# A change to a kernel

A Trainium2 kernel in raw Bass. Each change is traced through the code before it is run; then its result is given, and at the end why.

## The inputs

From the reference program:

~~~python
D_MODEL = 1024
BATCH = 1
SEQ = 1024
DEPTH = 1
CHUNK = 64
N_MEM = 256
RMS_EPS = 1e-6
ATT_HEADS = 16
ATT_KV_HEADS = 2
ATT_HEAD_DIM = 64
ATT_GROUP = ATT_HEADS // ATT_KV_HEADS
ATT_DIM = ATT_HEADS * ATT_HEAD_DIM
KV_DIM = ATT_KV_HEADS * ATT_HEAD_DIM
ATT_WINDOW = 128
WIN_CHUNKS = ATT_WINDOW // CHUNK
BAND = WIN_CHUNKS * CHUNK
NEG_INF = -1e30
RWKV_HEAD = 64
RWKV_HEADS = D_MODEL // RWKV_HEAD
RWKV_DIM = RWKV_HEADS * RWKV_HEAD
LORA_W = 64
LORA_A = 64
LORA_G = 128
RWKV_SHIFT_SIZES = (RWKV_DIM, RWKV_DIM, RWKV_DIM, LORA_W, LORA_A, LORA_G)
RWKV_SHIFT_DIM = 3 * RWKV_DIM + LORA_W + LORA_A + LORA_G
GN_EPS = 64e-5
IN_SIZES = (ATT_DIM, KV_DIM, KV_DIM, RWKV_SHIFT_DIM, D_MODEL, D_MODEL)
D_IN = ATT_DIM + 2 * KV_DIM + RWKV_SHIFT_DIM + 2 * D_MODEL
X_HEADS = 4
X_HEAD_DIM = D_MODEL // X_HEADS
D_FF = 2816
kernel_name = 'hybrid_swa_sinks_rwkv7_macaron_block'
~~~

The reference program's inputs, by name, type and shape:

~~~text
x: float32 [1, 1024, 1024]
mem: float32 [1, 256, 1024]
ffn1_norm: float32 [1, 1024]
ffn1_w_gate: float32 [1, 1024, 2816]
ffn1_w_up: float32 [1, 1024, 2816]
ffn1_w_down: float32 [1, 2816, 1024]
mix_norm: float32 [1, 1024]
w_in: float32 [1, 1024, 6656]
attn_sinks: float32 [1, 16]
rwkv_mu: float32 [1, 3328]
rwkv_w0: float32 [1, 1024]
rwkv_w2: float32 [1, 64, 1024]
rwkv_a0: float32 [1, 1024]
rwkv_a2: float32 [1, 64, 1024]
rwkv_g2: float32 [1, 128, 1024]
rwkv_k_k: float32 [1, 1024]
rwkv_k_a: float32 [1, 1024]
rwkv_r_k: float32 [1, 16, 64]
rwkv_ln_w: float32 [1, 1024]
rwkv_ln_b: float32 [1, 1024]
w_out: float32 [1, 1024, 1024]
cross_norm: float32 [1, 1024]
mem_norm: float32 [1, 1024]
w_cq: float32 [1, 1024, 1024]
w_ckv: float32 [1, 1024, 2048]
w_co: float32 [1, 1024, 1024]
ffn2_norm: float32 [1, 1024]
ffn2_w_gate: float32 [1, 1024, 2816]
ffn2_w_up: float32 [1, 1024, 2816]
ffn2_w_down: float32 [1, 2816, 1024]
final_norm: float32 [1024]
~~~

## The kernel

This version passes the check below. Parts that the changes do not touch are left out, as marked.

~~~python
import concourse.bass as bass
from concourse import mybir
from contextlib import ExitStack
import numpy as np
F32 = mybir.dt.float32
F32R = mybir.dt.float32r
ACT = mybir.ActivationFunctionType
ALU = mybir.AluOpType
AX = mybir.AxisListType
ds = bass.ds
P = 128
SBUF_WORDS = 53200
BASE_WORDS = 10116
D = 1024
KT = D // P
T = 1024
HALF = 512
NF = 2816 // P
CH = 64
NC = HALF // CH
PAIRS = 8
# ... lines 22 to 34 left out
    row, col = np.arange(P)[:, None], np.arange(P)[None, :]
# ... lines 36 to 48 left out
    where, at = {}, 0
# ... lines 50 to 53 left out
def build(nc, d, out, x_spill, m_spill, h_spill, a_spill):
    table, where = constants()
    ctx = ExitStack()
    with ctx:
        def sem(name):
            return ctx.enter_context(nc.semaphore(name))
# ... lines 60 to 63 left out
        bank = ctx.enter_context(nc.psum_tensor("bank", [P, 8, 512], F32))
# ... lines 65 to 91 left out
        def open_work(scope):
            work[0] = scope.enter_context(nc.sbuf_tensor(f"work{len(opened)}", [P, SBUF_WORDS - BASE], F32))
# ... lines 94 to 137 left out
        class Norm:
# ... lines 139 to 203 left out
            def dve(self, dve, squared_before=False, ready=None):
# ... lines 205 to 208 left out
                V.tensor_scalar(sums_in[:, 0:nb], bank[:, 6, 0:2 * nb].rearrange("p (a b) -> p a b", b=2), 1.0 / D,
                                RMS_EPS, ALU.mult, ALU.add).then_inc(self.averaged, 1)
# ... lines 211 to 237 left out
        def ffn(done, w_gate, w_up, w_down, norm_name):
# ... lines 239 to 246 left out
            def two_parts(name, *dims):
                return [scope.enter_context(nc.sbuf_tensor(f"{name}_{part}{done}", [P, *dims], F32R))
                        for part in ("high", "low")]
            work[0] = scope.enter_context(nc.sbuf_tensor(f"ffn_work{done}", [P, raw_words + 2 * T // 2 + post_words],
# ... lines 251 to 263 left out
            A_BANK, B_BANK, C_BANK = (0, 1), (2, 3), (4, 5)
# ... lines 265 to 302 left out
            with nc.Block() as block:
# ... lines 304 to 367 left out
                def _(pe):
                    mm = nc.tensor.matmul
# ... lines 370 to 517 left out
                def _(dve):
# ... lines 519 to 547 left out
                    def add(g, m):
                        first, bk, k = {0: (0, C_BANK, 1), 1: (4, B_BANK, 3), 2: (2, B_BANK, 6)}[m]
                        for e in range(2):
                            dve.wait_ge(s_prod, products_done(PRODUCTS * g + k, e))
                            dve.wait_ge(s_copied, 6 * g + {0: 0, 1: 4, 2: 2}[m] + e + 1)
                            V.tensor_tensor(post[first + e], bank[:, bk[e], :], post[first + e],
                                            ALU.add).then_inc(s_added, 1)
# ... lines 555 to 608 left out
                    def add_down(n):
                        if n == 0:
                            dve.wait_ge(s_back, 16)
                        for o in range(KT):
                            xs = xT[:, o, n * HALF:(n + 1) * HALF]
                            dve.wait_ge(s_down, KT * n + o + 1)
                            V.scalar_tensor_tensor(out=xs, in0=bank[:, BANK_OF[o], :], scalar=0.5, in1=xs,
                                                   op0=ALU.mult, op1=ALU.add).then_inc(s_out, 1)
# ... lines 617 to 643 left out
        THREE = ((0, 0), (0, 1), (1, 0))
        PARTS = ("high", "low")
# ... lines 646 to 649 left out
        hA = [scope.enter_context(nc.sbuf_tensor(f"mix_h_{part}", [P, KT, HALF], F32R)) for part in PARTS]
        pw = [scope.enter_context(nc.sbuf_tensor(f"mix_panel_{part}", [P, 2, KT, P], F32R)) for part in PARTS]
# ... lines 652 to 656 left out
        def shared():
# ... lines 658 to 674 left out
            with nc.Block() as block:
# ... lines 676 to 712 left out
                def _(pe):
                    nrm.pe(pe)
                    for j in range(5):
# ... lines 716 to 718 left out
                        for kt in range(KT):
                            if j == 0:
                                nrm.wait(pe, kt)
                            for n in range(2):
                                for wp, hp in THREE:
                                    last = nc.tensor.matmul(bank[:, 2 * (j % 3) + n, :], pw[wp][:, j % 2, kt],
                                                            h[hp][n][:, kt], start=kt + wp + hp == 0,
                                                            stop=kt == KT - 1 and wp == 1)
# ... lines 727 to 736 left out
                def _(act):
                    def round_panel(j):
                        act.wait_ge(s_pan[j % 3], loaded(j))
                        if j >= 2:
                            act.wait_ge(s_ready, j - 1)
                        nc.scalar.activation(pw[0][:, j % 2], panel[j % 3], ACT.Copy).then_inc(s_phigh, 1)
                    def first_panels(kt):
                        if 3 <= kt < 5:
                            round_panel(kt - 3)
                    nrm.act(act, None, first_panels)
                    dst = [kd[:, 0, CH:], kd[:, 1, CH:], vT[:, CH:], raw[:, 0, 1:], raw[:, 1, 1:]]
                    for j in range(5):
                        act.wait_ge(s_ready, j + 1)
                        if j + 2 < 5:
                            round_panel(j + 2)
# ... lines 752 to 759 left out
                def _(dve):
                    nrm.dve(dve)
                    dve.wait_ge(s_pad, 3)
                    for j, dst in enumerate([uT, ugT]):
# ... lines 764 to 766 left out
                        nc.vector.scalar_tensor_tensor(out=dst[:], in0=diff[:], scalar=par_u[:, j:j + 1],
                                                       in1=raw[:, j, 1:T + 1], op0=ALU.mult,
                                                       op1=ALU.add).then_inc(s_mix, 1)
# ... lines 770 to 776 left out
                    nc.vector.tensor_scalar(ugT[:], ugT[:], 0.5, 0.5, ALU.mult, ALU.add).then_inc(s_u, 1)
# ... lines 778 to 780 left out
        def mixer():
# ... lines 782 to 784 left out
            ITER = 2 * PAIRS
            PROJ = ["k", "r", "v", "q", "ga", "gb"]
            NP = len(PROJ)
            UNITS = ITER * NP
            raw = [a(KT, P) for _ in range(2)]
            prob, prob_t = a(NC, P), a(NC, P)
            base, before = ([a(NC, P) for _ in range(2)] for _ in range(2))
            assert a.at == KT * T
            scaled = a2(NC, 2, CH)
            g_out, oa, bonus = ([a2(HALF) for _ in range(2)] for _ in range(3))
            ar = [a2(NC, 3, CH) for _ in range(2)]
            zraw, zsave = a2(3, HALF + 1), a2(3, PAIRS)
# ... lines 797 to 802 left out
            b_tok, k_tok, v_tok = ([a2(NC, CH) for _ in range(2)] for _ in range(3))
            state = a2(PAIRS, 2, CH)
# ... lines 805 to 808 left out
            mx, es, den = a2(NC), a2(NC), a2(NC)
            root_in, root, minus_half = a2(4, 2), a2(4, 2), a2(4, 2)
            half = a2(3, PAIRS)
# ... lines 812 to 814 left out
            def by_chunk(t):
                return t.rearrange("p (a b) -> p a b", a=NC)
# ... lines 817 to 819 left out
            x_st, z_st = by_chunk(flat(prob_t)[:, 0:HALF]), by_chunk(work[:, HALF:T])
            pend = [a2(NC) for _ in range(2)]
# ... lines 822 to 824 left out
            def S(name):
                if name not in sems:
                    sems[name] = own.enter_context(nc.semaphore(name))
                return sems[name]
            def hs(t, e):
                return t[e * CH:(e + 1) * CH]
            def over_chunks(m, n=NC):
                return m.unsqueeze(1).broadcast_to([m.shape[0], n, m.shape[1]])
            def two(bk):
                return bank[:, bk:bk + 2, :].rearrange("p a (c b) -> p (a c) b", b=P)
            def one(bk):
                return bank[:, bk, :].rearrange("p (c b) -> p c b", b=CH)
# ... lines 837 to 845 stand in the diff
            s_raw = [sem(f"mix_panel_loaded{j}") for j in range(2)]
            s_lora = sem("lora_panels_loaded")
            s_zero = sem("mix_zeroed")
            s_half = [sem(f"second_half_loaded{kt}") for kt in range(KT)]
# ... lines 850 to 852 left out
            def col(unit):
                return COLS[PROJ[unit % NP]] + (unit // NP % PAIRS) * P
            with nc.Block() as block:
                @block.sync
                def _(sp):
                    def load(unit):
                        if unit >= UNITS:
                            return
                        if unit >= 2:
                            sp.wait_ge(S("panel_low"), unit - 1)
                        sp.dma_start(raw[unit % 2][:], w_in[:, :, col(unit):col(unit) + P]).then_inc(
                            s_raw[unit % 2], 16)
                    def load_lora(i):
                        at = i % PAIRS * P
# ... lines 867 to 871 left out
                    def write_merged(b):
                        sp.wait_ge(S("merged_ready"), b + 1)
                        at = b % PAIRS * T + b // PAIRS * HALF
                        sp.dma_start(m_spill[:, at:at + HALF], mrg[b % 2][:]).then_inc(s_mw[b % 2], 16)
                    def load_second_half():
                        sp.wait_ge(S("proj_ready"), NP * PAIRS)
                        for kt in range(KT):
                            for w in range(2):
                                sp.dma_start(hA[w][:, kt].bitcast(F32),
# ... lines 881 to 884 left out
                    for unit in range(2, NP + 2):
                        load(unit)
                    for i in range(ITER + 2):
                        if i + 1 < ITER:
                            load(NP * (i + 1) + 2)
                            load_lora(i + 1)
                            for j in range(3, NP + 2):
                                load(NP * (i + 1) + j)
                        if i == PAIRS - 2:
# ... lines 894 to 896 left out
                    for j in range(2):
                        sp.wait_ge(s_mw[j], 16 * PAIRS)
                @block.gpsimd
                def _(pool):
                    G = nc.gpsimd
                    def subtract_panel(unit):
                        if unit < UNITS:
                            pool.wait_ge(S("panel_high"), unit + 1)
                            G.tensor_tensor(pw[1][:, unit % 2], raw[unit % 2], pw[0][:, unit % 2].bitcast(F32),
                                            ALU.subtract).then_inc(S("panel_low"), 1)
                    def next_panel(i, j):
                        if i + 1 < ITER:
                            subtract_panel(NP * (i + 1) + j + 2)
                    def prepare(i):
                        p, live, out = i % PAIRS, i < ITER, i > 1
                        if live:
                            pool.wait_ge(S("proj_stored"), NP * i + 3)
                            if i < PAIRS:
# ... lines 915 to 929 left out
                        next_panel(i, 0)
                        if live:
# ... lines 932 to 935 left out
                            G.tensor_tensor(prob[:], prob[:], den.unsqueeze(2).broadcast_to([P, NC, P]),
                                            ALU.mult).then_inc(S("probs_ready"), 1)
                        next_panel(i, 1)
                        if live:
# ... lines 940 to 942 left out
                            G.tensor_tensor(ar[i % 2][:, :, 2, :], over_chunks(c("stack_ident")),
                                            ends.broadcast_to([P, NC, CH]), ALU.mult).then_inc(S("ends_ready"), 1)
                        if out:
                            pool.wait_ge(S("var_stored"), i - 1)
# ... lines 947 to 953 stand in the diff
                        G.tensor_tensor(x_st[:], x_st[:], over_chunks(c("join1")), ALU.mult).then_inc(
                            S("x_joined"), 1)
                        pool.wait_ge(S("x_joined"), i + 1)
                        G.tensor_tensor(x_st[:], x_st[:], over_chunks(c("stack_ident")), ALU.add).then_inc(
# ... lines 958 to 966 left out
                    pool.wait_ge(s_zero, 3)
                    for unit in range(NP + 2):
                        subtract_panel(unit)
                    for i in range(ITER + 2):
# ... lines 971 to 976 stand in the diff
                    def heads(out, lhs, rhs, start=True, stop=True):
# ... lines 978 to 996 stand in the diff
                        window = i // PAIRS * NC
                        first = NP * (i + 1)
                        def seen(name, k=1, j=1):
                            pe.wait_ge(S(name), i * k + j)
                        def seen_out(name, k=1, j=1):
                            pe.wait_ge(S(name), (i - 2) * k + j)
                        if live:
                            pe.wait_ge(S("proj_stored"), NP * i + 4)
                            for n in range(NC):
                                at = (window + n) * CH
# ... lines 1007 to 1018 stand in the diff
                            seen_out("state_ready", NC, NC)
                            mm(bank[:, C, :], c("centre"), y_sb[:], start=True, stop=True).then_inc(
                                S("centred"), 1)
                        if live:
                            seen("kk_squared")
                            seen("lora_stored")
                            for m in range(4):
                                last = mm(bank[:, F1, 2 * m:2 * m + 2], t1[:, m * P:(m + 1) * P],
                                          c("bd_ones")[:, ::CH], start=True, stop=True)
                            last.then_inc(S("kk_summed"), 1)
                            mm(bank[:, F0, :], lora[:, 1, :], ugT[:, tok], start=True,
                               stop=True).then_inc(S("lora_ready"), 1)
                        if more:
                            project(first + 1)
                        if out:
                            seen_out("yc_squared")
                            for m in range(4):
                                last = mm(bank[:, Y, 2 * m:2 * m + 2], ysq[:, m * P:(m + 1) * P],
                                          c("bd_ones")[:, ::CH], start=True, stop=True)
                            last.then_inc(S("var_ready"), 1)
                        if more:
                            project(first + 2)
                        if live:
                            seen("kk_spread")
                            for m in range(4):
                                last = nc.tensor.transpose(bank[:, F1, m * P:(m + 1) * P],
# ... lines 1045 to 1047 left out
                            for m in range(NC):
                                last = nc.tensor.transpose(two(F2)[:, m, :], prob[:, m, :], c("ident"))
                            last.then_inc(S("probs_transposed"), 1)
                        if more:
                            project(first + 3)
# ... lines 1053 to 1058 left out
                        if live:
                            seen("prob_t_stored")
                            seen("rk_ready")
                            mm(bank[:, F2, :], c("bd_ones"), t1[:], start=True, stop=True).then_inc(
                                S("bonus_ready"), 1)
                            seen("g_stored")
                            for n in range(NC):
                                for e in range(2):
                                    last = mm(hs(one(F0), e)[:, n, :], v_win[:, window + n, g * CH:(g + 1) * CH],
                                              prob_t[:, n, e * CH:(e + 1) * CH], start=True, stop=True)
# ... lines 1069 to 1075 stand in the diff
                        cur, old = ar[i % 2], ar[b % 2]
                        base_old, before_old, xt_old = base[b % 2], before[b % 2], xt[b % 2]
                        b_old, k_old, v_old = b_tok[b % 2], k_tok[b % 2], v_tok[b % 2]
                        xt_new = xt[i % 2]
                        def seen(name, k=1, j=1):
                            pe.wait_ge(S(name), i * k + j)
# ... lines 1082 to 1085 left out
                        def scores(bk, lhs, q):
                            for n in range(4 * q, 4 * q + 4):
                                for e in range(2):
                                    last = mm(hs(four(bk), e)[:, n % 4, :], hs(lhs, e)[:, n, :], rows(e, n),
                                              start=True, stop=True)
                            return last
                        def by_heads(bk, lhs, rhs, chunks):
                            for m, n in enumerate(chunks):
                                last = heads(one(bk)[:, m, :], lhs(n), rhs(n))
                            return last
                        def to_other(out, lhs, rhs):
                            for e in range(2):
                                last = mm(hs(out, 1 - e), hs(lhs, e), hs(rhs, e), start=True, stop=True)
                            return last
                        def score_slot(s):
                            every = range(NC)
                            if s == 0:
                                seen("rows_ready", 4, 4)
                                seen("oa_ready")
                                for n in every:
                                    heads(one(F0)[:, n, :], cur[:, n, 0, :], b_ch[:, n, :])
                                    last = to_other(one(F3)[:, n, :], cur[:, n, 0, :], b_ch[:, n, :])
                                last.then_inc(S("n_ready"), 1)
                            elif s == 1:
                                scores(F1, b_ch, 0).then_inc(S("b_scores_ready"), 1)
                            elif s == 2:
                                seen("bonus_used")
                                scores(F2, b_ch, 1).then_inc(S("b_scores_ready"), 1)
# ... lines 1114 to 1126 stand in the diff
                                seen("n_copied")
                                by_heads(F0, lambda n: vm[:, n * CH:(n + 1) * CH], lambda n: c("stack_ident"),
                                         every).then_inc(S("v_tok_ready"), 1)
                            else:
                                seen("base_stored", 2, 1)
                                by_heads(F1, lambda n: k_ch[:, n, :], lambda n: cur[:, n, 2, :],
                                         every).then_inc(S("k_tok_ready"), 1)
                        def level_slot(n, k, beside=None):
                            q = k % 2
                            chunks = range(4 * q, 4 * q + 4)
                            if k < 2:
                                if n == 0:
                                    seen("xt0_ready", 2, q + 1)
                                    if q == 0:
                                        seen("base_stored", 2, 2)
                                    else:
                                        seen("before_stored", 2, 1)
                                else:
                                    seen("n_masked", 4, n)
                                    seen("xt_added", 10, 2 * n - 1 + q)
                                for m, at in enumerate(chunks):
                                    last = to_other(one(ZB[q])[:, m, :], n_st[n % 2][:, at, :], xt_new[:, at, :])
                                    if m == 3:
                                        last.then_inc(S("z_ready"), 1)
                                    if beside and m > 0:
                                        chain_step(*beside, m - 1)
                            else:
# ... lines 1154 to 1175 stand in the diff
                                heads(y, v_old[:, n, :], before_old[:, n, CH:P], stop=False)
                            if part in (None, 1):
                                heads(y, state[:, pb, n % 2, :], old[:, n, 1, :], start=False, stop=False)
                                heads(y, sa, base_old[:, n, CH:P], start=False).then_inc(S("y_ready"), 1)
                        def chain_step(n, k, part=None):
                            if k == 0:
                                if part in (None, 0):
                                    seen_back("state_ready", NC, n)
                                    heads(bank[:, C, 0:CH], before_old[:, n, 0:CH], v_old[:, n, :], stop=False)
                                    heads(bank[:, C, 0:CH], old[:, n, 0, :], state[:, pb, n % 2, :],
# ... lines 1186 to 1188 left out
                            elif k == 1:
                                if part in (None, 0):
                                    seen_back("p1_stored", NC, n + 1)
                                    heads(bank[:, C, CH:2 * CH], xt_old[:, n, :], p1).then_inc(S("sa_ready"), 1)
                            else:
                                if part in (None, 0):
                                    seen_back("sa_stored", NC, n + 1)
                                    heads(bank[:, C, 2 * CH:3 * CH], k_old[:, n, :], v_old[:, n, :], stop=False)
                                if part in (None, 1):
                                    heads(bank[:, C, 2 * CH:3 * CH], b_old[:, n, :], sa, start=False).then_inc(
                                        S("state_sum_ready"), 1)
                        if back:
                            seen_back("xt_added", 10, 10)
                            if i > 1:
# ... lines 1203 to 1216 stand in the diff
                            outputs(NC - 1)
                    pe.wait_ge(s_zero, 3)
                    for unit in range(NP):
                        project(unit)
                    for i in range(ITER + 2):
                        prepare(i)
                        if i <= ITER:
                            solve(i)
                @block.scalar
                def _(act):
                    A = nc.scalar.activation
                    def round_panel(unit):
                        if unit < UNITS:
                            act.wait_ge(s_raw[unit % 2], 16 * (unit // 2 + 1))
                            if unit >= 2:
                                act.wait_ge(S("proj_ready"), unit - 1)
                            A(pw[0][:, unit % 2], raw[unit % 2], ACT.Copy).then_inc(S("panel_high"), 1)
                    def store(unit):
                        i, j = unit // NP, unit % NP
                        src = bank[:, unit % 2, :]
                        act.wait_ge(S("proj_ready"), unit + 1)
                        if j < 3:
                            if i > 0:
                                act.wait_ge(S("mixed"), 3 * i)
                            ins = A(zraw[:, j, 1:1 + HALF], src, ACT.Copy)
                        elif j == 3:
                            if i > 0:
                                act.wait_ge(S("att_scores_ready"), i)
                            ins = A(q_t[:], src, ACT.Copy)
                        else:
                            if i > 0:
                                act.wait_ge(S("oa_ready") if j == 4 else S("g_gated"), i)
                            ins = A((ga_t, gb_t)[j - 4][:], src, ACT.Tanh, scale=0.5)
                        ins.then_inc(S("proj_stored"), 1)
                    def prepare(i):
                        live, out = i < ITER, i > 1
                        p = i % PAIRS
                        def seen(name, k=1, j=1):
                            act.wait_ge(S(name), i * k + j)
                        def seen_out(name, k=1, j=1):
                            act.wait_ge(S(name), (i - 2) * k + j)
                        def next_unit(j):
                            if i + 1 < ITER:
                                store(NP * (i + 1) + j)
                                round_panel(NP * (i + 1) + j + 2)
                        if out:
                            seen_out("y_ready", NC, NC)
                            A(y_sb[:], bank[:, Y, :], ACT.Copy).then_inc(S("y_stored"), 1)
                        if live:
                            seen("lora_ready", 2, 1)
                            A(ld[:], bank[:, F0, :], ACT.Tanh, bias=half[:, 0, p:p + 1],
                              scale=0.5).then_inc(S("decay_tanh"), 1)
                            A(av[:], bank[:, F1, :], ACT.Tanh, bias=half[:, 1, p:p + 1],
# ... lines 1270 to 1281 left out
                        next_unit(0)
                        if live:
# ... lines 1284 to 1290 left out
                        if live:
                            seen("lora_ready", 2, 2)
                            A(g_raw[:], bank[:, F0, :], ACT.Copy, scale=0.5).then_inc(S("g_stored"), 1)
                        next_unit(1)
                        next_unit(2)
                        if live:
                            seen("probs_transposed")
                            A(flat(prob_t), flat(bank[:, F2:F2 + 2, :]), ACT.Copy, scale=0.5).then_inc(
                                S("prob_t_stored"), 1)
                        next_unit(3)
                        if live:
                            seen("bonus_used")
# ... lines 1303 to 1309 stand in the diff
                            act.wait_ge(S(name), i + 1)
                        def seen_back(name, n):
                            act.wait_ge(S(name), b * NC + n + 1)
                        if live:
                            seen("n_ready")
                            A(flat(x_st), bank[:, F3, :], ACT.Copy).then_inc(S("x_copied"), 1)
                            seen("n_stored")
                            A(flat(n_raw), bank[:, F0, :], ACT.Copy).then_inc(S("n_copied"), 1)
                        for s in range(SLOTS):
                            if live and s == 3:
                                seen("b_tok_ready")
                                A(flat(b_tok[i % 2]), bank[:, P1, :], ACT.Copy).then_inc(S("b_tok_stored"), 1)
                            elif live and s == 6:
                                seen("v_tok_ready")
                                A(flat(v_tok[i % 2]), bank[:, F0, :], ACT.Copy).then_inc(S("v_tok_stored"), 1)
# ... lines 1325 to 1332 stand in the diff
                                elif k == 1:
                                    seen_back("sa_ready", n)
                                    A(sa[:], bank[:, C, CH:2 * CH], ACT.Copy).then_inc(S("sa_stored"), 1)
                            if live and s >= SCORES and quarter(s)[1] < 2:
                                n, q = quarter(s)
                                act.wait_ge(S("z_ready"), 10 * i + 2 * n + 1 + q)
                                A(z_st[:, 4 * q:4 * q + 4], one(ZB[q])[:, 0:4], ACT.Copy).then_inc(S("z_stored"), 1)
                    act.wait_ge(s_zero, 3)
                    act.wait_ge(S("halves_ready"), 3)
                    round_panel(0)
                    round_panel(1)
                    for unit in range(NP):
                        store(unit)
                        round_panel(unit + 2)
                    for i in range(ITER + 2):
# ... lines 1348 to 1353 stand in the diff
                    steps = [0]
                    def mark(ins):
                        steps[0] += 1
                        ins.then_inc(S("dve_step"), 1)
                        return steps[0]
                    def after(step):
                        dve.wait_ge(S("dve_step"), step)
                    def prepare(i):
                        live, out = i < ITER, i > 1
                        p, b2 = i % PAIRS, i - 2
                        cur = ar[i % 2]
                        def seen(name, k=1, j=1):
                            dve.wait_ge(S(name), i * k + j)
                        def seen_out(name, k=1, j=1):
                            dve.wait_ge(S(name), b2 * k + j)
                        def mix(j, mu):
                            seen("diff_ready", 3, j + 1)
                            V.scalar_tensor_tensor(out=mixed[j][:], in0=mixed[j][:], scalar=par_of(mu, p),
                                                   in1=zraw[:, j, 1:1 + HALF], op0=ALU.mult,
                                                   op1=ALU.add).then_inc(S("mixed"), 1)
                        def store_var():
                            seen_out("var_ready")
                            V.tensor_scalar(root_in[:], bank[:, Y, 0:8].rearrange("p (a b) -> p a b", a=4),
                                            1.0 / CH, GN_EPS, ALU.mult, ALU.add).then_inc(S("var_stored"), 1)
                        if live:
# ... lines 1379 to 1381 left out
                            made = mark(V.scalar_tensor_tensor(out=prob[:], in0=two(F2), scalar=0.125,
                                                               in1=over_chunks(alibi), op0=ALU.mult, op1=ALU.add))
                            if i < PAIRS:
# ... lines 1385 to 1392 left out
                            V.tensor_tensor(prob[:], prob[:], mx.unsqueeze(2).broadcast_to([P, NC, P]),
                                            ALU.subtract).then_inc(S("att_shifted"), 1)
                            seen("ld_ready")
                            V.tensor_tensor_scan(cum[:], c("keep"), ld[:], 0.0, ALU.mult,
                                                 ALU.add).then_inc(S("cum_ready"), 1)
# ... lines 1398 to 1400 left out
                            made = mark(V.tensor_reduce(den[:], prob[:], AX.X, ALU.add))
# ... lines 1402 to 1409 left out
                            kp_made = mark(V.scalar_tensor_tensor(out=kp[:], in0=t2[:], scalar=1.0, in1=km[:],
                                                                  op0=ALU.add, op1=ALU.mult))
                            seen("kk_summed")
                            V.tensor_scalar(root_in[:], bank[:, F1, 0:8].rearrange("p (a b) -> p a b", a=4), 1e-24,
# ... lines 1414 to 1429 left out
                            kk_made = mark(V.tensor_tensor(kk[:], bank[:, F1, :], kk[:], ALU.mult))
                            after(kk_made)
                            made = mark(V.scalar_tensor_tensor(out=t2[:], in0=av[:], scalar=1.0, in1=kk[:],
                                                               op0=ALU.add, op1=ALU.mult))
# ... lines 1434 to 1440 left out
                        if out:
                            if not live:
# ... lines 1443 to 1446 left out
                        if out:
                            pb = b2 % PAIRS
# ... lines 1449 to 1453 left out
                            made = mark(V.scalar_tensor_tensor(out=yc[:], in0=yc[:], scalar=par_of("ln_w", pb),
                                                               in1=bonus[b2 % 2][:], op0=ALU.mult, op1=ALU.add))
# ... lines 1456 to 1461 left out
                        if live:
# ... lines 1463 to 1465 left out
                            V.scalar_tensor_tensor(out=oa[i % 2][:], in0=ga_t[:], scalar=1.0, in1=bank[:, F0, :],
                                                   op0=ALU.add, op1=ALU.mult).then_inc(S("oa_ready"), 1)
                            dve.wait_ge(S("proj_stored"), NP * i + 6)
                            seen("g_stored")
                            V.scalar_tensor_tensor(out=g_out[i % 2][:], in0=gb_t[:], scalar=1.0, in1=g_raw[:],
                                                   op0=ALU.add, op1=ALU.mult).then_inc(S("g_gated"), 1)
                            seen("bonus_ready")
                            V.tensor_tensor(bonus[i % 2][:], bank[:, F2, :], vm[:], ALU.mult).then_inc(
                                S("bonus_used"), 1)
                    def solve(i):
                        b, live, back = i - 1, i < ITER, 0 < i <= ITER
                        pb = b % PAIRS
                        base_new, before_new, xt_new = base[i % 2], before[i % 2], xt[i % 2]
                        def seen(name, k=1, j=1):
                            dve.wait_ge(S(name), i * k + j)
                        def part(t, q):
                            return t[:, 4 * q:4 * q + 4]
                        def store_base(q):
                            seen("b_scores_ready", 2, q + 1)
                            V.tensor_tensor(part(base_new, q), four((F1, F2)[q]), over_chunks(c("base_upto"), 4),
                                            ALU.mult).then_inc(S("base_stored"), 1)
                            seen("base_stored", 2, q + 1)
                            V.tensor_tensor(part(xt_new, q), part(xt_new, q), over_chunks(c("stack_ident"), 4),
                                            ALU.add).then_inc(S("xt0_ready"), 1)
                        def store_before(q):
                            seen("k_scores_ready", 2, q + 1)
                            V.tensor_tensor(part(before_new, q), four((F3, P0)[q]), over_chunks(c("before_upto"), 4),
                                            ALU.mult).then_inc(S("before_stored"), 1)
# ... lines 1494 to 1512 stand in the diff
                                if s == 0:
                                    seen("n_ready")
                                    V.tensor_tensor(n_st[0][:], one(F0), over_chunks(c("join2")), ALU.mult).then_inc(
                                        S("n_stored"), 1)
                                elif s in (1, 2):
                                    store_base(s - 1)
                                elif s in (4, 5):
# ... lines 1520 to 1527 stand in the diff
                                                       scalar=pend[b % 2][:, n:n + 1], in1=bank[:, C, 2 * CH:3 * CH],
                                                       op0=ALU.mult, op1=ALU.add).then_inc(S("state_ready"), 1)
                    for j, name in enumerate(("w0", "a0", "k_a")):
                        V.tensor_scalar(half[:, j, :], par[:, PAR.index(name), :], 0.5, None,
# ... lines 1532 to 1535 left out
                    for i in range(ITER + 2):
                        prepare(i)
                        if i <= ITER:
# ... lines 1539 to 1587 left out
        def cross():
# ... lines 1589 to 1591 left out
            work[0] = scope.enter_context(nc.sbuf_tensor("cross_work", [P, f32_words], F32))
            def two_parts(name, *dims):
                return [scope.enter_context(nc.sbuf_tensor(f"{name}_{part}", [P, *dims], F32R))
                        for part in ("high", "low")]
            src = two_parts("source", KT, T)
            pw = two_parts("panel", 2, KT, P)
# ... lines 1598 to 1610 left out
            assert max(rm_.at, rc.at, rn.at) <= BASE + f32_words
# ... lines 1612 to 1617 left out
            s_whigh, s_wlow, s_ready = sem("panel_high"), sem("panel_low"), sem("panel_products_ready")
# ... lines 1619 to 1624 left out
            def round_high(act, slot, k, pair):
# ... lines 1626 to 1628 left out
                nc.scalar.activation(pw[0][:, slot], raw[slot][:], ACT.Copy).then_inc(s_whigh, 1)
            def subtract_low(pool, slot, k):
                pool.wait_ge(s_whigh, k + 1)
                nc.gpsimd.tensor_tensor(pw[1][:, slot], raw[slot][:], pw[0][:, slot].bitcast(F32),
# ... lines 1633 to 1640 left out
            THREE = ((0, 0), (0, 1), (1, 0))
# ... lines 1642 to 1717 left out
            def project(done, w):
                k0 = 16 * done
                with nc.Block() as block:
# ... lines 1721 to 1762 left out
                    def _(dve):
                        if not done:
                            dve.wait_ge(s_x, 16)
                        for o in range(KT):
                            dve.wait_ge(s_ready, k0 + o + 1)
                            nc.vector.tensor_tensor(xT[:, o, :], flat(bank[:, 2 * (o % 4):2 * (o % 4) + 2, :]),
                                                    xT[:, o, :], ALU.add).then_inc(s_padd, 1)
# ... lines 1770 to 1780 left out
            with nc.Block() as block:
# ... lines 1782 to 1791 left out
                def _(pe):
                    mm = nc.tensor.matmul
# ... lines 1794 to 1881 left out
                def _(dve):
# ... lines 1883 to 1885 left out
                    with dve.Fori(0, XH) as i:
                        step = [0]
                        def link(ins):
                            step[0] += 1
                            ins.then_inc(s_step, 1)
                            dve.wait_ge(s_step, i * 3 + step[0])
# ... lines 1892 to 1945 left out
~~~

## The check

Each version is built for the chip and then run in the instruction-level simulator with its race detector on. The run must end, and the outputs must be finite and agree with the reference within bounds. A version can fail by a data race, a semaphore race, a deadlock, NaN or inf, wrong values, a read of memory that it has not written, or a refusal by the build. The simulator fills memory that was never written with NaN and refuses most reads of bytes that still belong to an earlier tile.

## Change 1, to the kernel above

~~~diff
--- before.py
+++ after.py
@@ -837,9 +837,10 @@
             def four(bk):
                 return bank[:, bk, :].rearrange("p (c b) -> p c b", b=P)
             P0, P1, F0, F1, F2, F3, C, Y = range(8)
-            ZB, TB, XB = (F2, F3), (P0, P1), (F0, F1)
-            SCORES, CHAIN = 8, 3 * NC
+            ZB, TXB = (F2, F3), (F0, F1)
+            SCORES, FIRST_CHAIN = 8, 4
             SLOTS = SCORES + 4 * len(LEVELS)
+            assert SLOTS == FIRST_CHAIN + 3 * NC
             TERMS = 3 * KT
             def quarter(s):
                 return divmod(s - SCORES, 4)
@@ -947,7 +948,7 @@
                             G.tensor_tensor(root[:], root_in[:], minus_half[:], ALU.pow).then_inc(
                                 S("var_rooted"), 1)
                         next_panel(i, 2)
-                        for j in range(3, NP):
+                        for j in range(3, NP - 1):
                             next_panel(i, j)
                     def solve(i):
                         pool.wait_ge(S("x_copied"), i + 1)
@@ -971,6 +972,7 @@
                         prepare(i)
                         if i < ITER:
                             solve(i)
+                        next_panel(i, NP - 1)
                 @block.tensor
                 def _(pe):
                     mm = nc.tensor.matmul
@@ -978,19 +980,19 @@
                         for e in range(2):
                             last = mm(hs(out, e), hs(lhs, e), hs(rhs, e), start=start, stop=stop)
                         return last
-                    def project(unit):
-                        if unit >= UNITS:
-                            return
-                        pe.wait_ge(S("panel_low"), unit + 1)
-                        if unit >= 2:
-                            pe.wait_ge(S("proj_stored"), unit - 1)
-                        for kt in range(KT):
-                            if unit == NP * PAIRS:
+                    def project(unit, first=0, end=TERMS):
+                        if first == 0:
+                            pe.wait_ge(S("panel_low"), unit + 1)
+                            if unit >= 2:
+                                pe.wait_ge(S("proj_stored"), unit - 1)
+                        for term in range(first, end):
+                            kt, (wp, hp) = term // 3, THREE[term % 3]
+                            if unit == NP * PAIRS and term % 3 == 0:
                                 pe.wait_ge(s_half[kt], 32)
-                            for wp, hp in THREE:
-                                last = mm(bank[:, unit % 2, :], pw[wp][:, unit % 2, kt], hA[hp][:, kt],
-                                          start=kt + wp + hp == 0, stop=kt == KT - 1 and wp == 1)
-                        last.then_inc(S("proj_ready"), 1)
+                            last = mm(bank[:, unit % 2, :], pw[wp][:, unit % 2, kt], hA[hp][:, kt],
+                                      start=term == 0, stop=term == TERMS - 1)
+                        if end == TERMS:
+                            last.then_inc(S("proj_ready"), 1)
                     def prepare(i):
                         live, out, more = i < ITER, i > 1, i + 1 < ITER
                         p, g, tok = i % PAIRS, i % PAIRS // 4, slice(i // PAIRS * HALF, (i // PAIRS + 1) * HALF)
@@ -1007,12 +1009,12 @@
                                 last = heads(two(F2)[:, n, :], q_t[:, n * CH:(n + 1) * CH], kd[:, g, at:at + P])
                             last.then_inc(S("att_scores_ready"), 1)
                             pe.wait_ge(s_lora, 48 * i + 48)
+                            if i > 0:
+                                pe.wait_ge(S("xt_added"), 10 * i)
                             mm(bank[:, F0, :], lora[0:CH, 0, :], uT[0:CH, tok], start=True, stop=True)
                             mm(bank[:, F1, :], lora[CH:P, 0, :], uT[CH:P, tok], start=True,
                                stop=True).then_inc(S("lora_ready"), 1)
                         if more:
-                            if i > 0:
-                                pe.wait_ge(S("xt_added"), 10 * i)
                             project(first)
                         if out:
                             seen_out("y_stored")
@@ -1069,7 +1071,6 @@
                             last.then_inc(S("att_out_ready"), 1)
                         if more:
                             project(first + 4)
-                            project(first + 5)
                     def solve(i):
                         b, live, back = i - 1, i < ITER, 0 < i <= ITER
                         pb = b % PAIRS
@@ -1114,13 +1115,15 @@
                             elif s == 3:
                                 seen("ends_ready", 2, 2)
                                 if i + 1 < ITER:
-                                    pe.wait_ge(S("proj_stored"), NP * (i + 2))
+                                    pe.wait_ge(S("proj_stored"), NP * (i + 1) + 4)
                                 by_heads(P1, lambda n: b_ch[:, n, :], lambda n: cur[:, n, 2, :],
                                          every).then_inc(S("b_tok_ready"), 1)
                             elif s == 4:
                                 seen("x_copied")
                                 scores(F3, k_ch, 0).then_inc(S("k_scores_ready"), 1)
                             elif s == 5:
+                                if i + 1 < ITER:
+                                    pe.wait_ge(S("proj_stored"), NP * (i + 1) + 5)
                                 scores(P0, k_ch, 1).then_inc(S("k_scores_ready"), 1)
                             elif s == 6:
                                 seen("n_stored")
@@ -1154,22 +1157,14 @@
                                 seen("z_stored", 10, 2 * n + 1 + q)
                                 if n == 0:
                                     seen("x0_ready")
-                                    if q == 0:
-                                        seen("before_stored", 2, 2)
-                                        seen("v_tok_stored")
-                                    else:
-                                        seen("b_tok_stored")
-                                        seen("k_tok_stored")
+                                    seen("k_tok_stored" if q else "v_tok_stored")
                                 else:
                                     seen("x_added", 8, 2 * n - 1 + q)
                                 for m, at in enumerate(chunks):
-                                    grown = to_other(one(TB[q])[:, m, :], x_st[:, at, :], z_st[:, at, :])
-                                    if m == 3:
-                                        grown.then_inc(S("xt_grown"), 1)
+                                    last = to_other(one(TXB[q])[:, m, :], x_st[:, at, :], z_st[:, at, :])
                                     if n < 4:
-                                        last = heads(one(XB[q])[:, m, :], z_st[:, at, :], x_st[:, at, :])
-                                if n < 4:
-                                    last.then_inc(S("x_grown"), 1)
+                                        last = heads(one(TXB[q])[:, 4 + m, :], z_st[:, at, :], x_st[:, at, :])
+                                last.then_inc(S("grown"), 1)
                         def outputs(n, part=None):
                             y = one(Y)[:, n, :]
                             if part in (None, 0):
@@ -1203,14 +1198,19 @@
                                 pe.wait_ge(S("yc_stored"), i - 1)
                                 pe.wait_ge(S("merged_ready"), i - 1)
                         for s in range(SLOTS):
-                            step = divmod(s, 3) if back and s < CHAIN else None
+                            step = divmod(s - FIRST_CHAIN, 3) if back and s >= FIRST_CHAIN else None
                             if live and s < SCORES:
                                 score_slot(s)
-                            elif live and quarter(s)[1] < 2:
-                                level_slot(*quarter(s), beside=step)
-                                continue
                             elif live:
-                                level_slot(*quarter(s))
+                                beside = step if quarter(s)[1] < 2 else None
+                                level_slot(*quarter(s), beside=beside)
+                                if i + 1 < ITER:
+                                    if s == SCORES:
+                                        seen("b_tok_stored")
+                                    at = [(s - SCORES + j) * TERMS // (SLOTS - SCORES) for j in range(2)]
+                                    project(NP * (i + 2) - 1, *at)
+                                if beside:
+                                    continue
                             if step:
                                 chain_step(*step)
                         if back:
@@ -1303,7 +1303,6 @@
                             A(bonus[i % 2][:], bonus[i % 2][:], ACT.Identity, bias=par_of("ln_b", p),
                               scale=1.0).then_inc(S("bonus_ready_ln"), 1)
                         next_unit(4)
-                        next_unit(5)
                     def solve(i):
                         b, live, back = i - 1, i < ITER, 0 < i <= ITER
                         def seen(name):
@@ -1325,8 +1324,8 @@
                             elif live and s == 7:
                                 seen("k_tok_ready")
                                 A(flat(k_tok[i % 2]), bank[:, F1, :], ACT.Copy).then_inc(S("k_tok_stored"), 1)
-                            if back and s < CHAIN:
-                                n, k = divmod(s, 3)
+                            if back and s >= FIRST_CHAIN:
+                                n, k = divmod(s - FIRST_CHAIN, 3)
                                 if k == 0:
                                     seen_back("p1_ready", n)
                                     A(p1[:], bank[:, C, 0:CH], ACT.Copy).then_inc(S("p1_stored"), 1)
@@ -1348,6 +1347,9 @@
                         prepare(i)
                         if i <= ITER:
                             solve(i)
+                        if i + 1 < ITER:
+                            store(NP * (i + 2) - 1)
+                            round_panel(NP * (i + 2) + 1)
                 @block.vector
                 def _(dve):
                     V = nc.vector
@@ -1494,19 +1496,18 @@
                         def level_slot(n, q):
                             def columns(t, odd):
                                 return t.rearrange("p c (b two m) -> p c b two m", two=2, m=LEVELS[n])[:, :, :, odd]
-                            seen("xt_grown", 10, 2 * n + 1 + q)
+                            seen("grown", 10, 2 * n + 1 + q)
                             if n > 0:
                                 seen("xt_added", 10, 2 * n - 1 + q)
                             else:
                                 seen("xt0_ready", 2, q + 1)
                             xt_q, x_q = columns(part(xt_new, q), 1), columns(part(x_st, q), 0)
-                            V.tensor_tensor(xt_q, columns(one(TB[q])[:, 0:4], 1), xt_q, ALU.add).then_inc(
+                            V.tensor_tensor(xt_q, columns(one(TXB[q])[:, 0:4], 1), xt_q, ALU.add).then_inc(
                                 S("xt_added"), 1)
                             if n < 4:
-                                seen("x_grown", 8, 2 * n + 1 + q)
                                 if n > 0:
                                     seen("x_added", 8, 2 * n - 1 + q)
-                                V.tensor_tensor(x_q, columns(one(XB[q])[:, 0:4], 0), x_q, ALU.add).then_inc(
+                                V.tensor_tensor(x_q, columns(one(TXB[q])[:, 4:8], 0), x_q, ALU.add).then_inc(
                                     S("x_added"), 1)
                         for s in range(SLOTS):
                             if live:
@@ -1520,8 +1521,8 @@
                                     store_before(s - 4)
                                 elif s >= SCORES and quarter(s)[1] > 1:
                                     level_slot(quarter(s)[0], quarter(s)[1] - 2)
-                            if back and s < CHAIN and s % 3 == 2:
-                                n = s // 3
+                            if back and s >= FIRST_CHAIN and (s - FIRST_CHAIN) % 3 == 2:
+                                n = (s - FIRST_CHAIN) // 3
                                 dve.wait_ge(S("state_sum_ready"), b * NC + n + 1)
                                 dve.wait_ge(S("state_ready"), b * NC + n)
                                 V.scalar_tensor_tensor(out=state[:, pb, (n + 1) % 2, :], in0=state[:, pb, n % 2, :],
~~~

### Trace

1. Hunks in order.
- Names: `ZB` keeps (F2, F3); `TXB` = (F0, F1) replaces `TB` (P0, P1) and `XB`; `FIRST_CHAIN` = 4; an assert is added.
- Pool: `next_panel(i, 5)` moves after `solve(i)`.
- PE `project`: takes a term range, and the `UNITS` guard goes.
- PE `prepare`: the `xt_added` wait moves above the F0/F1 lora products; `project(first + 5)` goes.
- PE scores: s=3 (P1) waits `proj_stored` +4; s=5 (P0) waits +5.
- PE levels: both products go to one bank, with one semaphore `grown`; waits on `before_stored` 2 and `b_tok_stored` go.
- PE slots: the chain starts at slot 4; unit NP*(i+2)-1 is spread over slots 8..27.
- ACT: unit 5's store and rounding move after solve; chain indices shift.
- DVE: `grown`, `TXB` columns 4:8, chain indices shift.

2. Does the assert hold? Ten `xt_added` per iteration at two per level gives five levels, so SLOTS = 8 + 20 = 28, and 4 + 3*8 = 28. The first chain step is s=4 (0,0), the last s=27 (7,2). All three engines use the same shift.

3. Term ranges: TERMS = 24 over 20 slots. s=8 gives [0,1), s=9 [1,2), s=12 [4,6), s=17 [10,12), s=27 [22,24). None is empty and only s=8 has first 0, so its waits run once. Only s=27 increments `proj_ready`. Term 0 is kt 0, (0,0); term 23 is kt 7, (1,0), matching the old start and stop. Calls reach at most unit NP*ITER-1 under `i + 1 < ITER`, so the lost guard matters nowhere.

4. Is the open group in its bank safe? Unit 6(i+2)-1 is odd, hence P1. The Trainium skill's PSUM page says a `first_mm` elsewhere in the bank would clear its bits. During slots 8..27 PE writes F0..F3, C and Y; nothing else writes P1. The last P1 tenant is `b_tok` at s=3, read by ACT; `seen("b_tok_stored")` at s == SCORES precedes term 0. That closes it.

5. P1 at s=3: the previous unit there is first+3, whose store makes count NP*(i+1)+4, as waited. P0 at s=5: unit first+4, count +5, as waited. For i=15 neither wait runs. Unit 95 is read from P1 by ACT at the end of iteration 14. DVE's `g_gated` in prepare(15) waits `proj_stored` 96 before `bonus_used`, and PE waits `bonus_used` at s=2. Ordered.

6. P0 afterwards: DVE `store_before(1)` reads it, and prepare(i+1) writes unit 6(i+2) there. The removed `before_stored` 2 wait guarded P0 as `TB[0]`, which no longer exists. The new writer follows `pe.wait_ge(S("xt_added"), 10 * i)`; those adds come after `store_before(1)` in the strict FIFO of VectorE. The chain's read of `before_old` chunks 4..7 likewise follows `seen_back("xt_added", 10, 10)`.

7. F0/F1 as `TXB`: at level 0, F0 held v_tok (s=6), and s=10 waits `v_tok_stored`; F1 held k_tok (s=7), and s=11 waits `k_tok_stored`. At level n, q=0 waits `x_added` 8i+2n-1, exactly the count after level n-1, q=0; q=1 waits 8i+2n. Each `x_added` follows its `xt_added` on DVE. Level 4 has no x part and its DVE read ends at `xt_added` 10; the lora products now wait for 10*i before writing F0/F1. The att scores above that wait use F2/F3, whose ACT z reads were awaited by `z_stored`.

8. Could DVE read a bank while PE still writes it? `grown` sits on the slot's last matmul, after both halves. At level 4 `last` is the final `to_other`, so ten increments match `seen("grown", 10, 2n+1+q)`. x_st is overwritten only after `grown`, hence after PE has read it. `one(TXB[q])` has eight chunks of 64, so 4:8 is the region written by `4 + m`: 8*64*4 = 2048 bytes, one bank.

9. Is the lost `b_tok_stored` wait missed at i=15? b_tok[1] is read by the chain of i=16. ACT copies b_tok at s=3 before k_tok at s=7, and PE waits `k_tok_stored` at s=11; ACT is strict FIFO. It holds.

10. Panels, for cycles. PE at s=8 wants `panel_low` 6(i+2), given by Pool `next_panel(i, 3)` in prepare. `next_panel(i, 4)` wants unit first+6 rounded; ACT does that in `next_unit(4)` after `proj_ready` first+5, met by `project(first + 4)`. The unit after that, first+7, is rounded after ACT's solve, needs `proj_ready` first+6, met at s=27, then Pool subtracts it. PE needs it in prepare(i+1) `project(first + 1)`. i=0: units 11 and 13; i=14: unit 95 and a rounding of 97, dropped by `unit < UNITS`. No cycle, and pw slot 1 is not overwritten while being read.

11. Second half: SP waits `proj_ready` 48, now met at the end of PE solve(6). SP has already queued loads 44..49 and lora 7. Solve(6) needs none of the later loads. The order of `write_merged` there is left out; with each write one or two iterations behind, iteration 6 needs only an earlier one. Unit 48 is projected in prepare(7), with `s_half[kt]` tested at term % 3 == 0.

12. Chain against slots. s=4: PE (0,0), then ACT p1. s=5: PE waits p1, ACT sa. s=6: PE v_tok, then (0,2) on sa; ACT takes v_tok; DVE state. s=7: (1,0) waits state 1. s=10: DVE `grown`, while PE (2,0) waits the state DVE added at s=9. s=27: PE level, terms, (7,2); DVE level, then state. No engine waits on a later slot. With `beside`, the chain parts run inside `level_slot`, then the terms, then `continue`, so no step is doubled.

13. Does the later chain end expose old buffers? `ar` and base of parity i+1 are rewritten after data derived from `lora_ready` of i+1 or from later scores, and PE issues those after all of solve(i). The exact producers of some rows are left out. C is rewritten in prepare(i+1) after `seen_out("state_ready", NC, NC)`, covering the add of slot 27.

14. gb_t: the store of unit 5 for i+1 waits `g_gated` i+1, made in DVE prepare(i); its consumer waits `proj_stored` NP*(i+1)+6, which ACT gives after solve(i), ahead of its prepare(i+1). Both directions are ordered.

15. Weighing: no fault found. The riskiest new access is the projection held open in P1 across twenty slots, closed by `seen("b_tok_stored")` and by the move of `TB` out of P1. Residual risk lies in left-out lines and in orders that rest on FIFO completion. A pass is forecast.

Verdict before the run: it passes the check (chance of passing: 86 in 100).

### Result

The version failed with a data race.

~~~text
PsumBankConflict: PSUM bank conflict (core 0): PE WRITE(bank) and the earlier PE WRITE(bank) both use PSUM bank 2, partitions 0-31, and nothing orders them: the earlier instruction is PE instruction #3704 and engine PE is only synchronized with PE instructions through #3692. PSUM collision: two Tensor Engine matmuls from different row tiles (stationary operands at SBUF partitions 64 and 0, tiling mode 64x64) write the same PSUM bank quadrant (partitions 0-63 and 0-63) without ordering. The PE array runs different row tiles of one tiling mode concurrently; on trn2 this is NRT error 1004 (PSUM_COLLISION) at 4 or more fp32 columns per matmul and silently wrong sums at 1-2 columns.
Prior Instruction I-7611 :  PE Matmult out=[dt.float32@bank_set+1024:[[4096, 64], [1, 64]]] in=[dt.float32@arena_set+651908:[[10116, 64], [1, 64]], dt.float32@arena_set+652420:[[10116, 64], [1, 64]]] start_tensor_calc=True stop_tensor_calc=True tile_size=(64, 64) tile_position=(64, 0) 
Current Instruction I-7612 :  PE Matmult out=[dt.float32@bank_set+1280:[[4096, 64], [1, 64]]] in=[dt.float32@arena_set+4996:[[10116, 64], [1, 64]], dt.float32@arena_set+4484:[[10116, 64], [1, 64]]] start_tensor_calc=True stop_tensor_calc=True tile_size=(64, 64) tile_position=(0, 0) 
~~~

## Trying a fix

Instruction I-7611 writes `bank_set+1024`, bank 2 (F0), column 0, from row tile 64; I-7612 writes `bank_set+1280`, column 256 of that bank, from row tile 0. Both reach partitions 0-63. The first is `to_other(one(TXB[q])[:, m, :], ...)` at m = 0, e = 1; the second is `heads(one(TXB[q])[:, 4 + m, :], ...)`, e = 0. `to_other` crosses the halves and `heads` does not, so the single `TXB` bank sets row tiles against each other with no wait between. A repair must separate the two products without taking P0 or P1 back. `ZB[q]` serves: its z products also use `to_other`, `z_stored` frees it, and the next level's z waits `xt_added`. As level 4's add then reads F2/F3, the `10 * i` wait must precede the attention scores.

~~~diff
--- before.py
+++ after.py
@@ -1005,4 +1005,6 @@
                         if live:
                             pe.wait_ge(S("proj_stored"), NP * i + 4)
+                            if i > 0:
+                                pe.wait_ge(S("xt_added"), 10 * i)
                             for n in range(NC):
                                 at = (window + n) * CH
@@ -1010,6 +1012,4 @@
                             last.then_inc(S("att_scores_ready"), 1)
                             pe.wait_ge(s_lora, 48 * i + 48)
-                            if i > 0:
-                                pe.wait_ge(S("xt_added"), 10 * i)
                             mm(bank[:, F0, :], lora[0:CH, 0, :], uT[0:CH, tok], start=True, stop=True)
                             mm(bank[:, F1, :], lora[CH:P, 0, :], uT[CH:P, tok], start=True,
@@ -1162,5 +1162,5 @@
                                     seen("x_added", 8, 2 * n - 1 + q)
                                 for m, at in enumerate(chunks):
-                                    last = to_other(one(TXB[q])[:, m, :], x_st[:, at, :], z_st[:, at, :])
+                                    last = to_other(one(ZB[q])[:, m, :], x_st[:, at, :], z_st[:, at, :])
                                     if n < 4:
                                         last = heads(one(TXB[q])[:, 4 + m, :], z_st[:, at, :], x_st[:, at, :])
@@ -1503,5 +1503,5 @@
                                 seen("xt0_ready", 2, q + 1)
                             xt_q, x_q = columns(part(xt_new, q), 1), columns(part(x_st, q), 0)
-                            V.tensor_tensor(xt_q, columns(one(TXB[q])[:, 0:4], 1), xt_q, ALU.add).then_inc(
+                            V.tensor_tensor(xt_q, columns(one(ZB[q])[:, 0:4], 1), xt_q, ALU.add).then_inc(
                                 S("xt_added"), 1)
                             if n < 4:
~~~

F0 and F1 now take only `heads` products in the levels, F2 and F3 only `to_other` ones, so no quadrant meets two row tiles. Reuse of `ZB[q]` is bracketed by `z_stored` before and `xt_added` 2n+1+q after; `grown` still follows both products. The moved wait names adds of the previous solve, so no cycle appears. The remaining risk is a second fault in the shifted chain, the split projection or the left-out lines, which the first message could hide. Chance of passing: 85 in 100.

The patched version passed the check.

The run confirms that the patched version passes; it was not run on a chip. The patch cures the fault and keeps `grown`, the split projection and the free P0 and P1. It gives up the single bank for both products and any overlap of the attention scores with the last `xt_added`. The two products can also be separated in time: with all four `to_other` calls of a slot issued first, a wait for their completion before the `heads` calls would order them in `TXB[q]`. The moved wait was not tested alone.

## Why change 1 failed

The rule, from the message and the Trainium skill's PSUM page: different row tiles of one tiling mode must not write one bank and quadrant at the same time, even at disjoint columns, and software must order them. Before the change, `TB` (P0, P1) took the `to_other` products and `XB` (F0, F1) the `heads` products, so these two never shared a bank.

The fault is one that a chip meets: the PSUM page measured error 1004 at four or more fp32 columns, and these write 64 (this kernel not run there).

The trace in hindsight. Step 8 went wrong. It looked at this very bank and closed on "4:8 is the region written by `4 + m`: 8*64*4 = 2048 bytes, one bank". It tested size and the PE-to-DVE order, and assumed that two PE writes at disjoint columns need nothing between them. Step 7 likewise checked `TXB` only against ACT and DVE.

The printed helpers decide it: `mm(hs(out, 1 - e), hs(lhs, e), ...)` against `mm(hs(out, e), hs(lhs, e), ...)`. A model stood in the code too: `score_slot(0)` puts `heads` in F0 and `to_other` in F3.

Step 15 then named the open P1 group as the riskiest access and overlooked the merged banks. The patched version leaves that group as it was and passes. The term ranges of step 3 and the `proj_stored` counts of step 5 hold.

To carry over. When a change puts outputs of two sub-128 matmul helpers into one PSUM bank, write down each one's row tile, tiling mode and output quadrant; different row tiles of one tiling mode on the same quadrant need separate banks, or a completion wait or an explicit drain between them, even at disjoint columns.
